# A change to a kernel

A Trainium2 kernel in raw Bass. Each change is traced through the code before it is run; then its result is given, and at the end why.

## The inputs

From the reference program:

~~~python
D_MODEL = 1024
BATCH = 1
SEQ = 1024
DEPTH = 1
N_MIXERS = 2
N_META = 16
CHUNK = 64
FRONT_PAD = CHUNK - N_META
MLSTM_HEADS = 4
MLSTM_DQK = 128
MLSTM_DV = 256
GLA_HEADS = 4
GLA_DK = 128
GLA_DV = 256
GLA_GATE_RANK = 16
GLA_TAU = 16.0
N_GROUPS = 4
EXPERTS_PER_GROUP = 8
N_EXPERTS = N_GROUPS * EXPERTS_PER_GROUP
TOP_K = 2
D_EXPERT = 512
MOE_BLOCK = 128
DEEPNORM_ALPHA = (2.0 * DEPTH) ** 0.25
DEEPNORM_BETA = (8.0 * DEPTH) ** -0.25
LN_EPS = 1e-5
NEG = -1e30
kernel_name = "hybrid_mlstm_gla_hier_moe_deepnorm"
~~~

The reference program's inputs, by name, type and shape:

~~~text
x: float32 [1, 1024, 1024]
meta_tokens: float32 [16, 1024]
l0_w_in: float32 [1024, 3080]
l0_b_gates: float32 [8]
l0_head_norm_w: float32 [1024]
l0_w_out: float32 [1024, 1024]
l0_ln1_g: float32 [1024]
l0_ln1_b: float32 [1024]
l0_w_group: float32 [1024, 4]
l0_b_group: float32 [4]
l0_w_router: float32 [1024, 32]
l0_b_router: float32 [32]
l0_w_gate: float32 [32, 1024, 512]
l0_w_up: float32 [32, 1024, 512]
l0_w_down: float32 [32, 512, 1024]
l0_ln2_g: float32 [1024]
l0_ln2_b: float32 [1024]
l1_w_in: float32 [1024, 3088]
l1_w_gate_up: float32 [16, 512]
l1_b_gate: float32 [512]
l1_head_norm_w: float32 [1024]
l1_w_out: float32 [1024, 1024]
l1_ln1_g: float32 [1024]
l1_ln1_b: float32 [1024]
l1_w_group: float32 [1024, 4]
l1_b_group: float32 [4]
l1_w_router: float32 [1024, 32]
l1_b_router: float32 [32]
l1_w_gate: float32 [32, 1024, 512]
l1_w_up: float32 [32, 1024, 512]
l1_w_down: float32 [32, 512, 1024]
l1_ln2_g: float32 [1024]
l1_ln2_b: float32 [1024]
~~~

## The kernel

This version passes the check below. Parts that the changes do not touch are left out, as marked.

~~~python
import concourse.bass as bass
from concourse import mybir
F32 = mybir.dt.float32
F32R = mybir.dt.float32r
BF16 = mybir.dt.bfloat16
I32 = mybir.dt.int32
U32 = mybir.dt.uint32
ALU = mybir.AluOpType
ACT = mybir.ActivationFunctionType
AX = mybir.AxisListType.X
P = 128
D = 1024
# ... lines 13 to 15 left out
NT = T // P
# ... lines 17 to 27 left out
NE = 32
# ... lines 29 to 32 left out
EXTRA = 16
ITEMS = NE + EXTRA
# ... lines 35 to 44 left out
NL = GPAD + NE
def wait(eng, sem, value):
    if isinstance(value, int) and value <= 0:
        return
    eng.wait_ge(sem, value)
def tile_cols(m):
    return slice(NMETA + m * P, NMETA + (m + 1) * P)
def halves(p):
    return slice(p * HALF, (p + 1) * HALF)
def build(nc, hcat, w_in, b_gates, head_norm_w, w_out, ln1_g, ln1_b, w_group, b_group, w_router,
# ... lines 55 to 63 left out
    cursor = [base]
    offsets = {}
    def at(name, shape, dt=F32):
        n = 1
        for s in shape[1:]:
            n *= s
        t = nc.alloc_sbuf_tensor_at(name, list(shape), dt, offset=cursor[0])
        offsets[name] = cursor[0]
        cursor[0] += (n * (2 if dt == BF16 else 4) + 31) // 32 * 32
        assert cursor[0] <= nc.sbuf_usable_end, (name, cursor[0])
        return t
# ... lines 75 to 106 left out
    lst = at("lst", [P, 2, 6])
    lmv = at("lmv", [P, 2, 4])
# ... lines 109 to 111 left out
    r_iota = at("r_iota", [P, P])
# ... lines 113 to 115 left out
    tokrow = at("tokrow", [P, ITEMS], I32)
    dstrow = at("dstrow", [P, ITEMS], I32)
    eidx = at("eidx", [1, ITEMS], I32)
    npm1 = at("npm1", [1, 4], I32)
# ... lines 120 to 126 left out
    slots = cursor[0]
    whi = [at(f"whi{s}", [P, PIECE], F32R) for s in range(2)]
    wlo = [at(f"wlo{s}", [P, PIECE], F32R) for s in range(2)]
    x_at = cursor[0]
    xhi = at("xhi", [P, KC, TA], F32R)
    xlo = at("xlo", [P, KC, TA], F32R)
    work = cursor[0]
# ... lines 134 to 136 left out
    xt_at = cursor[0]
    xt = [at(f"xt{i}", [P, D]) for i in range(2)]
    stage = [at(f"stage{i}", [P, 512]) for i in range(3)]
    gate_at = cursor[0]
# ... lines 141 to 144 left out
    cursor[0] = gate_at
    xtm = at("xtm", [NMETA, D])
    cursor[0] = xt_at
    cm_part = [at(f"cm_part{i}", [H, T], BF16) for i in range(3)]
    cursor[0] = offsets["gT"]
    wi = at("wi", [H, T])
    cursor[0] = offsets["aT"]
    wi_part = [at(f"wi_part{i}", [H, T], BF16) for i in range(2)]
    cursor[0] = xt_at + 3 * T * 2
    wi_part.append(at("wi_part2", [H, T], BF16))
    raw_out = [raw[1], nc.alloc_sbuf_tensor_at("raw_out1", [P, PIECE], F32, offset=offsets["wlo1"])]
    cursor[0] = offsets["raw0"]
# ... lines 157 to 163 left out
    assert cursor[0] <= offsets["stage0"]
    cursor[0] = offsets["stage0"]
    g1 = at("g1", [P, D])
# ... lines 167 to 169 left out
    qsT = at("qsT", [P, H, P])
    ks = at("ks", [P, H, P])
    r_kn = at("r_kn", [P, 4, NT, 2])
    r_eq = at("r_eq", [P, NT, 2, EXTRA], BF16)
    def over(t, name, shape, dt=F32):
        return nc.alloc_sbuf_tensor_at(name, list(shape), dt, offset=offsets[t])
    hres = [over(f"qkT{i}", f"hres{i}", [P, D]) for i in range(2)]
    z1 = [over(f"osig{i}", f"z1_{i}", [P, D]) for i in range(2)]
    h1t = [over(f"vext{i}", f"h1t{i}", [P, D]) for i in range(2)]
    h1T = over("cst", "h1T", [P, KC, P])
    cursor[0] = x_at
# ... lines 181 to 183 left out
    assert cursor[0] <= work
    cursor[0] = offsets["raw0"]
# ... lines 186 to 195 left out
    cursor[0] = offsets["cm_rows"]
# ... lines 197 to 200 left out
    r_oh = at("r_oh", [P, NT, 2, NE], BF16)
    r_a = at("r_a", [P, NT, NE], BF16)
    r_acum = at("r_acum", [P, NT + 1, NE], BF16)
    r_rank = at("r_rank", [P, NT, 2])
    r_pen = at("r_pen", [P, GROUPS])
    r_in = at("r_in", [P, NE])
    r_ex = at("r_ex", [P, 3, NE])
    assert cursor[0] <= offsets["hnw"]
    r_rhsx = [over("r_oh", f"r_rhsx{i}", [P, 2, NT, 2, EXTRA], BF16)[:, i] for i in range(2)]
    cursor[0] = offsets["qsT"]
    r_ohr = [at(f"r_ohr{i}", [P, 2, P], BF16) for i in range(2)]
    r_rhs = [at(f"r_rhs{i}", [P, 2, 2, NE], BF16) for i in range(2)]
    r_junk = at("r_junk", [P, 2, NE])
    r_t1 = at("r_t1", [P, NE])
    r_big = at("r_big", [P, NE])
    r_g4 = at("r_g4", [P, NT, GROUPS])
    r_s = at("r_s", [P, 4, NT])
    cursor[0] = offsets["qsT"]
    r_ohrx = at("r_ohrx", [P, NT, 2, P], BF16)
    cursor[0] = offsets["qsT"]
    r_pr = at("r_pr", [P, NT, 2, NE], BF16)
    r_c8 = at("r_c8", [P, NT, 2, 8])
    assert cursor[0] <= offsets["r_kn"]
    cursor[0] = offsets["yt1"]
    r_cnt = at("r_cnt", [P, NE])
    r_ex8 = at("r_ex8", [P, NE, 8])
    r_e = at("r_e", [1, 3, ITEMS])
    r_cmp = at("r_cmp", [1, EXTRA, NE])
    assert cursor[0] <= offsets["tix0"]
    hh = [over(("raw1", "whi0")[n // 4], f"hh{n}", [P, 4, D])[:, n % 4, :] for n in range(NT)]
    yy = [over(("raw_up", "raw_down", "whi1", "wlo1")[n // 2], f"yy{n}", [P, 2, 2, D])[:, n % 2] for n in range(NT)]
    ln2_gb = over("wlo0", "ln2_gb", [P, 2, D])
    g2, b2 = ln2_gb[:, 0, :], ln2_gb[:, 1, :]
    diags = nc.alloc_sbuf_tensor_at("diags", [P, 11, P], F32, offset=offsets["wlo0"] + 2 * D * 4)
    BY_PE = (1, 3, 4, 6, 7)
    SUM_BANK = {1: (0, 1), 3: (2, 3), 4: (4, 7), 6: (5, 6), 7: (0, 1)}
# ... lines 237 to 242 left out
    LIST_COLS = slice(0, NE)
    RANK_COLS = slice(64, 64 + NE)
    COUNT_COLS = slice(128, 128 + NE)
    CC_COLS = slice(384, 384 + NL)
    S = {}
# ... lines 248 to 266 left out
    scattered = [sem(f"scattered{s}") for s in range(2)]
    rows_landed = [sem(f"rows_landed{n}") for n in range(NT)]
    names = """wg_in small_in xm_landed ln1_in consts xT_mm x_hi x_lo wg_hi wg_lo wo_hi wo_lo grow_mm grow_cp
        gtok_mm g_cols g_logs b_mm aT_mm m_rows mb_mm g_arg gate_exp
# ... lines 271 to 277 stand in the diff
    N = {n: sem(n) for n in names}
    gate_w = w_gate.rearrange("e (p k) n -> e p (k n)", k=KC)
    up_w = w_up.rearrange("e (p k) n -> e p (k n)", k=KC)
    down_w = w_down.rearrange("e (p k) n -> e p (k n)", k=FC)
# ... lines 282 to 297 left out
    def _(sp):
        vec = lambda v, n: v.rearrange("(a n) -> a n", a=1).to_broadcast([n, v.shape[0]])
# ... lines 300 to 306 left out
        for part in range(4):
            c = slice(part * 1024, (part + 1) * 1024)
# ... lines 309 to 338 left out
        def load_residual(i):
            if i < 2:
                sp.wait_ge(N["qs_done"], 7 + i)
                sp.wait_ge(N["kx_mm"], 8)
# ... lines 343 to 351 stand in the diff
        sp.wait_ge(N["lo_done"], lo_count(4))
        load_qk(0)
        load_qk(1)
        sp.wait_ge(N["wi_in"], 48)
# ... lines 356 to 367 left out
        sp.dma_start(g1[:], vec(ln1_g, P)).then_inc(N["ln1_in"], 16)
# ... lines 369 to 371 left out
        for c in range(2, NT):
            load_qk(c)
            load_o(c)
            if c == 5:
                sp.wait_ge(N["cc_out"], 16)
                sp.dma_start(cgb[:].rearrange("p a n -> p (a n)"), cc_dram.rearrange("(o a) n -> o (a n)", o=1).to_broadcast([P, 2 * NL])).then_inc(N["cc_in"], 16)
# ... lines 378 to 380 left out
        load_residual(1)
        sp.wait_ge(N["wo_lo"], KC)
        load_expert(0, 0, 0)
        for i in range(2, NT):
# ... lines 385 to 400 stand in the diff
                load_expert(j, e, 1)
                load_expert(i * 2 + (2 + par), expert_of(i * 2 + (2 + par)), 0)
                load_expert(j, e, 2)
        j = pairs_m1 * 2 + 1
        e = expert_of(j)
        load_expert(j, e, 1)
        load_expert(j, e, 2)
        sp.wait_ge(N["g_mm"], pairs_m1 * 4 + 4)
# ... lines 409 to 413 left out
        for s in range(2):
            sp.wait_ge(scattered[s], pairs_m1 * 16 + 16)
# ... lines 416 to 425 left out
        for q in range(2):
            sp.wait_ge(N["f_out"], NT + q)
            c = slice(q * 512, (q + 1) * 512)
# ... lines 429 to 431 left out
    def _(pool):
# ... lines 433 to 452 left out
        g.iota(r_iota[:].bitcast(I32), [[1, P]], base=0, channel_multiplier=0)
# ... lines 454 to 457 left out
        g.tensor_copy(r_iota[:], r_iota[:].bitcast(I32))
# ... lines 459 to 480 left out
        last.then_inc(N["ones_ready"], 1)
        last_token, last_row = pool.to_reg(T - 1), pool.to_reg(2 * T - 1)
        def gather(j, b):
            if isinstance(j, int):
# ... lines 485 to 490 stand in the diff
                g.tensor_copy(rows, tokrow[:, bass.ds(j, 1)]).then_inc(tix_ready[b], 2)
                pool.wait_ge(N["xgT_mm"], (j - 1) * 2)
                pool.wait_ge(tix_ready[b], j - b + 2)
                pool.sem_inc(N["pool_passed"], 1)
            g.indirect_dma_start(xg[b][:], None, h1_dram[0:T, :], bass.IndirectOffsetOnAxis(rows.bitcast(U32), 0),
                                 bounds_check=last_token, oob_is_err=False).then_inc(gathered[b], 16)
        def scatter(j, b):
            jj = slice(j, j + 1) if isinstance(j, int) else bass.ds(j, 1)
            wait(pool, scattered[b], (j - b) * 8)
            g.tensor_copy(dix[b][:], dstrow[:, jj]).then_inc(dix_ready[b], 2)
            wait(pool, N["y_cp"], j * 2 + 2)
            wait(pool, dix_ready[b], j - b + 2)
# ... lines 503 to 520 stand in the diff
        for j in range(4):
            scatter(pairs_m2 * 2 + j, j % 2)
    @block.scalar
    def _(act):
        a = nc.scalar
# ... lines 526 to 532 left out
        def hi_first(part):
            act.wait_ge(first_landed[part], 16)
            c = slice(part * 1024, (part + 1) * 1024)
            a.activation(whi[0][:, c], raw[0][:, c], ACT.Copy).then_inc(N["hi_done"], 1)
        def wo_hi(q, ks_):
            act.wait_ge(out_landed[q], 16)
            act.wait_ge(N["v_mm"], len(VU) - 1 + q)
            for k in ks_:
                c = slice(k * 512, (k + 1) * 512)
                a.activation(whi[q][:, c], raw_out[q][:, c], ACT.Copy, scale=hnw[:, k:k + 1]).then_inc(N["wo_hi"], 1)
        def x_hi(n):
            for q in (2 * n, 2 * n + 1):
                half = q % 2
                act.wait_ge(N["xT_mm"], q + 1)
                a.activation(xhi[:, 4 * half:4 * half + 4, tile_cols(n)], ps[4 + q % 4][:].rearrange("p (k t) -> p k t", k=4), ACT.Copy).then_inc(N["x_hi"], 1)
# ... lines 548 to 630 left out
        def logit_constants():
            act.wait_ge(N["cc_mm"], 1)
            a.activation(ccs[:], ps[N_BANK[0]][0:2, CC_COLS], ACT.Copy).then_inc(N["cc_cp"], 1)
            for k in range(KC):
                last = a.activation(wgr[:, k, :], wgr[:, k, :], ACT.Copy, scale=gbc[:, k, 0:1])
            last.then_inc(N["wg_scaled"], 1)
            act.wait_ge(N["cc_cp"], 1)
            act.dma_start(cc_dram, ccs[:]).then_inc(N["cc_out"], 16)
# ... lines 639 to 663 left out
        def h1_store(i):
            act.wait_ge(N["h1_done"], i + 1)
            act.dma_start(h1_dram[i * P:(i + 1) * P, :], h1t[i % 2][:]).then_inc(h1_stored[i % 2], 16)
# ... lines 667 to 673 left out
        def hi_expert(j, k, p):
            wait(act, ex_landed[k][p], j * 16 + 16)
            if k == 0:
                wait(act, N["g_mm"], j * 2 + (p - 1))
            elif k == 1:
                wait(act, N["u2_mm"], j * 2 + (p - 1))
            else:
                wait(act, N["y2_mm"], j * 3 + (p - 1))
            a.activation(whi[k][:, halves(p)], raw_e[k][:, halves(p)], ACT.Copy).then_inc(e_hi[k], 1)
# ... lines 683 to 688 left out
        def silu(j):
            wait(act, N["g_mm"], j * 2 + 2)
# ... lines 691 to 702 left out
            z_T(i)
            h1_store(i)
        act.wait_ge(N["y_mm"], 2 * NT - 1)
        for p in range(2):
# ... lines 707 to 722 stand in the diff
                a.activation(hh[n], hh[n], ACT.Copy, scale=ALPHA).then_inc(N["f_scaled"], 1)
        def item(j, b, ahead=2):
            if ahead:
                hi_expert(j + 1, 1, 0)
                hi_expert(j + 1, 1, 1)
            if not ahead:
                scale_rows((0, 2))
            hidden_hi(j)
            if not ahead:
                act.wait_ge(N["w_arg"], 1)
                a.activation(r_g4[:], r_g4[:], ACT.Exp)
                a.activation(r_s[:, 1, :], r_s[:, 0, :], ACT.Exp).then_inc(N["w_exp"], 1)
            if ahead == 2:
                hi_expert(j + 2, 0, 0)
            if ahead:
                silu(j + 1)
            if ahead == 2:
                hi_expert(j + 2, 0, 1)
                xg_hi(j + 2, b)
            y_out(j, b, 0)
            if not ahead:
                scale_rows((5,))
            if ahead:
                hi_expert(j + 1, 2, 0)
            y_out(j, b, 1)
            if ahead:
# ... lines 749 to 754 stand in the diff
        item(pairs_m1 * 2, 0, ahead=1)
        item(pairs_m1 * 2 + 1, 1, ahead=0)
        def squares(n, done):
            act.wait_ge(N["f_mean"], done)
# ... lines 759 to 777 left out
    def _(dve):
        v = nc.vector
        tt, ts, stt = v.tensor_tensor, v.tensor_scalar, v.scalar_tensor_tensor
# ... lines 781 to 784 left out
        def newton_rsqrt(y, x, tmp):
            ts(y.bitcast(I32), x.bitcast(I32), -0.5, float(0x5F3759DF), ALU.mult, ALU.add)
            dve.drain()
            for _ in range(3):
                tt(tmp, y, y, ALU.mult)
                dve.drain()
                stt(tmp, tmp, -0.5, x, ALU.mult, ALU.mult)
                dve.drain()
                stt(y, tmp, 1.5, y, ALU.add, ALU.mult)
                dve.drain()
        def rsqrt_column(y, x, tmp):
# ... lines 796 to 800 left out
            for _ in range(3):
                stt(tmp, y, y, x, ALU.mult, ALU.mult)
                dve.drain()
                stt(y, tmp, 1.5, y, ALU.add, ALU.mult)
                dve.drain()
        def lo(g):
            for part in range(2):
                dve.wait_ge(N["hi_done"], lo_count(g - 1) + part + 1)
                c = halves(part)
                tt(wlo[g % 2][:, c], raw[g % 2][:, c], whi[g % 2][:, c].bitcast(F32), ALU.subtract).then_inc(N["lo_done"], 1)
        def lo_first(part):
            dve.wait_ge(N["hi_done"], part + 1)
            c = slice(part * 1024, (part + 1) * 1024)
            tt(wlo[0][:, c], raw[0][:, c], whi[0][:, c].bitcast(F32), ALU.subtract).then_inc(N["lo_done"], 1)
        def wo_lo(q, ks_):
            for k in ks_:
                dve.wait_ge(N["wo_hi"], KC * q + k + 1)
                c = slice(k * 512, (k + 1) * 512)
                stt(wlo[q][:, c], raw_out[q][:, c], hnw[:, k:k + 1], whi[q][:, c].bitcast(F32), ALU.mult, ALU.subtract).then_inc(N["wo_lo"], 1)
        def x_lo(n):
            for q in (2 * n, 2 * n + 1):
                half = q % 2
                dve.wait_ge(N["x_hi"], q + 1)
                cols = (slice(None), slice(4 * half, 4 * half + 4), tile_cols(n))
                tt(xlo[cols], ps[4 + q % 4][:].rearrange("p (k t) -> p k t", k=4), xhi[cols].bitcast(F32), ALU.subtract).then_inc(N["x_lo"], 1)
# ... lines 826 to 830 left out
        tt(wg16[:, :, 2 * H:], wg_raw[:], wg16[:, :, 0:2 * H].bitcast(F32), ALU.subtract).then_inc(N["wg_lo"], 1)
# ... lines 832 to 836 left out
        tt(xlo[:, :, 0:NMETA], ps[4][:, 0:KC * NMETA].rearrange("p (k t) -> p k t", k=KC), xhi[:, :, 0:NMETA].bitcast(F32), ALU.subtract).then_inc(N["x_lo"], 1)
# ... lines 838 to 847 left out
        tt(gts[:], rows16[:, :, 0:2 * H], bg[:].unsqueeze(1).to_broadcast([P, NG, 2 * H]), ALU.add)
# ... lines 849 to 851 left out
        stt(glf[:], gts[:, :, H:2 * H], -1.0, gts[:, :, H:2 * H], ALU.mult, ALU.max).then_inc(N["g_cols"], 1)
# ... lines 853 to 856 left out
        stt(glf[:], gts[:, :, H:2 * H], 0.0, gtmp[:], ALU.min, ALU.subtract).then_inc(N["g_cols"], 1)
# ... lines 858 to 861 left out
        tt(ga[:], gts[:, :, 0:H], gb[:], ALU.subtract).then_inc(N["g_cols"], 1)
# ... lines 863 to 879 left out
        tt(wi[:].rearrange("p (n t) -> p n t", t=P), mcar[:, 1:NG].unsqueeze(2).to_broadcast([H, NT, P]), cm[:, 1:, :], ALU.subtract).then_inc(N["wi_arg"], 1)
        ts(cm_part[0][:], cm_flat, -1.0, None, ALU.mult)
        dve.drain()
        stt(at_[:, 0:NT, :].rearrange("p n t -> p (n t)"), cm_flat, -1.0, cm_part[0][:], ALU.mult, ALU.subtract)
# ... lines 884 to 886 left out
        tt(cm_part[2][:], at_[:, 0:NT, :].rearrange("p n t -> p (n t)"), cm_part[1][:], ALU.subtract).then_inc(N["cm_split"], 1)
# ... lines 888 to 895 left out
        stt(garg[:, 0, 1:, :], gb[:, 1:, :], -1.0, gcm[:], ALU.mult, ALU.subtract)
        tt(garg[:, 1], ga[:], mlast, ALU.subtract)
        tt(warg[:], mprev, mlast, ALU.subtract).then_inc(N["g_arg"], 1)
# ... lines 899 to 901 left out
        tt(wi[:], wi[:], wi_part[0][:], ALU.subtract)
# ... lines 903 to 905 left out
        tt(wi_part[2][:], wi[:], wi_part[1][:], ALU.subtract).then_inc(N["wi_split"], 1)
# ... lines 907 to 909 left out
        tt(ks[0:NMETA], ps[F_BANK[0]][0:NMETA, :].rearrange("p (h d) -> p h d", h=H), gexp[0:NMETA, 1, 0, :].unsqueeze(2).to_broadcast([NMETA, H, DQ]), ALU.mult).then_inc(N["ksm_done"], 1)
# ... lines 911 to 918 left out
        def scale_k(c):
            dve.wait_ge(N["kx_mm"], c + 2)
            dve.wait_ge(N["u_mm"], 4 * c + 4)
            tt(ks[:], ps[F_BANK[0]][:].rearrange("p (h d) -> p h d", h=H), gexp[:, 1, 1 + c, :].unsqueeze(2).to_broadcast([P, H, DQ]), ALU.mult).then_inc(N["ks_done"], 1)
        def scale_q(c):
            dve.wait_ge(N["b_row_mm"], c + 1)
            wait(dve, N["n_mm"], 4 * c)
            tt(qsT[:].rearrange("p h t -> p (h t)"), ps[F_BANK[1]][:], qkT[c % 2][:, 0].rearrange("p h t -> p (h t)"), ALU.mult).then_inc(N["qs_done"], 1)
        def head_norm(c):
            dve.wait_ge(N["num_done"], 4 * c + 4)
            for h in range(H):
                v.bn_stats(bst[:, h, :], num[:, h, 0:DV])
            den = num[:, :, DV:DV + 1].rearrange("p h o -> p (h o)")
            stt(ep[:, 0, :], den, -1.0, den, ALU.mult, ALU.max)
            dve.drain()
            for h in range(H):
                v.bn_aggr(bmv[:, h, :], bst[:, h, :])
# ... lines 936 to 947 left out
            stt(ep[:, 7, :], mean, -1.0, ep[:, 5, :], ALU.mult, ALU.mult).then_inc(N["rs_done"], 1)
# ... lines 949 to 953 left out
        def gated_lo(c):
            for q in range(2):
                dve.wait_ge(N["o_hi"], 2 * c + q + 1)
                cols = (slice(None), slice(4 * q, 4 * q + 4), tile_cols(c))
                tt(xlo[cols], ps[U_BANK[q]][:].rearrange("p (k t) -> p k t", k=4), xhi[cols].bitcast(F32), ALU.subtract).then_inc(N["o_lo"], 1)
        def state(c):
            for h in range(H):
                dve.wait_ge(N["u_mm"], 4 * c + 5 + h)
                stt(cst[:, h, :], cst[:, h, :], wprev[:, 1 + c, h:h + 1], ps[U_BANK[h % 2]][:, 0:DV + 1], ALU.mult, ALU.add).then_inc(N["c_done"], 1)
                if c == NT - 2:
                    wo_lo(0, range(4 + h, 5 + h))
        def residual(i, q):
            s = slice(q * 512, (q + 1) * 512)
            if q == 0:
                dve.wait_ge(res_landed[i % 2], 16 * (i // 2 + 1))
                dve.wait_ge(N["ot_mm"], 2 * (NT - 1) + 2 * (i > 0))
# ... lines 970 to 992 stand in the diff
        def logit_terms():
            dve.wait_ge(N["cc_in"], 16)
            dve.wait_ge(N["ln1_in"], 16 * 8)
            dve.wait_ge(N["ones_ready"], 1)
            dve.wait_ge(N["n_mm"], 4 * NT)
            dve.wait_ge(N["consts"], 3)
            ts(cgb[:, 0, :], cgb[:, 0, :], -1.0, None, ALU.mult)
            tt(cgb[:, 1, :], cgb[:, 1, :], bgr[:], ALU.add)
# ... lines 1001 to 1007 stand in the diff
            dve.drain()
            stt(row, row, lmv[:, b, 2:3], cgb[:, 1, :], ALU.mult, ALU.add)
            dve.drain()
            v.max(r_gv[:, i, :], row[:, 0:GPAD])
            dve.drain()
            v.max_index(r_gi[:, i, :], r_gv[:, i, :], row[:, 0:GPAD])
            dve.drain()
            tt(r_pen[:], iota_g, r_gi[:, i, 0:1].to_broadcast([P, GROUPS]), ALU.not_equal)
            dve.drain()
            stt(r_in[:].rearrange("p (g e) -> p g e", g=GROUPS), r_pen[:].unsqueeze(2).to_broadcast([P, GROUPS, PER_GROUP]), NEG,
                row[:, GPAD:].rearrange("p (g e) -> p g e", g=GROUPS), ALU.mult, ALU.add)
            dve.drain()
            v.max(r_tv[:, i, :], r_in[:])
            dve.drain()
            v.max_index(r_ti[:, i, :], r_tv[:, i, :], r_in[:])
            dve.drain()
# ... lines 1024 to 1034 stand in the diff
            for k in range(2):
                stt(r_junk[:, k, :], r_oh[:, i, k, :], 1.0, ps[F_BANK[0]][:, RANK_COLS], ALU.mult, ALU.mult, accum_out=r_rank[:, i, k:k + 1])
            dve.drain()
            tt(r_ohr[i % 2][:], iota_s, r_rank[:, i, :].unsqueeze(2).to_broadcast([P, 2, P]), ALU.is_equal).then_inc(N["r_slot"], 1)
        def red(out, in_, op):
            v.tensor_reduce(out, in_, AX, op)
        def token_rows(bank, cols, at_col):
            n = cols.stop - cols.start
            stt(r_t1[:, 0:n], ps[bank][:, cols], 0.5, r_big[:, 0:n], ALU.is_lt, ALU.mult)
            dve.drain()
            stt(dstrow[:, at_col:at_col + n], ps[bank][:, cols], -1.0, r_t1[:, 0:n], ALU.add, ALU.add)
            dve.drain()
            return ts(tokrow[:, at_col:at_col + n], dstrow[:, at_col:at_col + n], 1, None, ALU.arith_shift_right)
        def item_count():
            dve.wait_ge(N["cnt_mm"], 1)
            v.tensor_copy(r_cnt[:], ps[U_BANK[1]][:, COUNT_COLS])
            dve.drain()
            tt(r_ex8[:], r_cnt[:].unsqueeze(2).to_broadcast([P, NE, 8]), r_thr[:].unsqueeze(1).to_broadcast([P, NE, 8]), ALU.is_gt)
            dve.drain()
            red(r_ex[:, 0, :], r_ex8[:], ALU.add)
            dve.drain()
# ... lines 1056 to 1061 stand in the diff
            dve.drain()
            red(r_e[:, 1, 0:EXTRA], r_cmp[:], ALU.add)
            v.tensor_copy(npm1[:, 1:2], r_e[:, 2, 0:1])
            dve.drain()
            ts(r_e[:, 0, NE:], r_e[:, 1, 0:EXTRA], float(NE - 1), None, ALU.min)
            ts(npm1[:, 0:1], npm1[:, 1:2], 1, None, ALU.arith_shift_right)
            dve.drain()
            v.tensor_copy(eidx[:], r_e[:, 0, :])
            ts(npm1[:, 2:3], npm1[:, 0:1], -1.0, None, ALU.add).then_inc(N["routed_n"], 1)
        def past_128():
            thr = r_thr[:].unsqueeze(1).to_broadcast([P, 2 * NT, 8])
            flat = lambda ap: ap.rearrange("p n k -> p (n k)")
            tt(r_c8[:].rearrange("p n k j -> p (n k) j"), flat(r_rank[:]).unsqueeze(2).to_broadcast([P, 2 * NT, 8]), thr, ALU.is_ge)
            tt(r_pr[:].rearrange("p n k e -> p (n k) e"), r_oh[:].rearrange("p n k e -> p (n k) e"), r_ex[:, 2, :].unsqueeze(1).to_broadcast([P, 2 * NT, NE]), ALU.mult)
            dve.drain()
            red(flat(r_kn[:, 0]), r_c8[:].rearrange("p n k j -> p (n k) j"), ALU.add)
            red(flat(r_kn[:, 1]), r_pr[:].rearrange("p n k e -> p (n k) e"), ALU.add)
        def past_128_items():
            flat = lambda ap: ap.rearrange("p n k -> p (n k)")
            rank, over_c, base, slot, item_x = flat(r_rank[:]), flat(r_kn[:, 0]), flat(r_kn[:, 1]), flat(r_kn[:, 2]), flat(r_kn[:, 3])
            dve.drain()
            stt(slot, over_c, -float(P), rank, ALU.mult, ALU.add)
            tt(base, base, over_c, ALU.add)
            dve.drain()
            stt(item_x, over_c, 1.0, base, ALU.min, ALU.mult)
            dve.drain()
            tt(r_eq[:].rearrange("p n k j -> p (n k) j"), r_iota[:, 1:EXTRA + 1].unsqueeze(1).to_broadcast([P, 2 * NT, EXTRA]),
               item_x.unsqueeze(2).to_broadcast([P, 2 * NT, EXTRA]), ALU.is_equal)
# ... lines 1090 to 1098 stand in the diff
            dve.drain()
            token_rows(U_BANK[1], slice(0, EXTRA), NE).then_inc(N["routed_x"], 1)
        def expert_weights():
            tt(r_g4[:], lg[:, :, 0:GROUPS], r_gv[:, :, 0:1].to_broadcast([P, NT, GROUPS]), ALU.subtract)
            tt(r_s[:, 0, :], r_tv[:, :, 1], r_tv[:, :, 0], ALU.subtract).then_inc(N["w_arg"], 1)
# ... lines 1104 to 1112 left out
        def weight_diagonals(j):
            dve.drain()
            dve.wait_ge(N["g_mm"], j * 2 + 2)
# ... lines 1116 to 1140 left out
        residual(0, 0)
        residual(0, 1)
        gate_rows(NT - 1)
        norm_sums(0)
        gated_lo(NT - 1)
        residual(1, 0)
        residual(1, 1)
        norm_rows(0)
        logit_terms()
        norm_sums(1)
        norm_rows(1)
        top_two(0)
        residual(2, 0)
        residual(2, 1)
        slots(0)
        norm_sums(2)
        top_two(1)
        slots(1)
        norm_rows(2)
        residual(3, 0)
        residual(3, 1)
        top_two(2)
# ... lines 1163 to 1180 stand in the diff
            for q in range(2):
                wait(dve, N["xg_hi"], j * 2 + (q + 1))
                s = slice(4 * q, 4 * q + 4)
                tt(xglo[b][:, s, :].rearrange("p k t -> p (k t)"), ps[q][:], xghi[b][:, s, :].rearrange("p k t -> p (k t)").bitcast(F32), ALU.subtract).then_inc(N["xg_lo"], 1)
        def times_up(j):
            wait(dve, N["silu_done"], j + 1)
            wait(dve, N["u2_mm"], j * 2 + 2)
            tt(gu[:], sg[:], ps[3][:], ALU.mult).then_inc(N["gu_done"], 1)
# ... lines 1189 to 1206 stand in the diff
                lo_expert(j + 1, 1, 0)
            hidden_lo(j)
# ... lines 1209 to 1215 stand in the diff
            if ahead == 2:
                lo_expert(j + 2, 0, 0)
                lo_expert(j + 2, 0, 1)
                xg_lo(j + 2, b)
# ... lines 1220 to 1230 stand in the diff
        item(pairs_m1 * 2 + 1, 1, ahead=0)
        def expert_sum(n):
            dve.wait_ge(N["f_scaled"], (0, 2, 5).index(n) + 1)
            dve.wait_ge(rows_landed[n], 32)
            stt(hh[n], yy[n][:, 0, :], wts[:, n, 0:1], hh[n], ALU.mult, ALU.add)
# ... lines 1236 to 1238 left out
            stt(hh[n], yy[n][:, 1, :], wts[:, n, 1:2], hh[n], ALU.mult, ALU.add, accum_out=fsum[:, n, 0:1])
# ... lines 1240 to 1244 left out
        def centred(n):
            dve.drain()
            stt(yy[n][:, 1, :], hh[n], fneg[:, n:n + 1], g2, ALU.add, ALU.mult)
        def spread(m):
            cols = slice(m, m + 4)
# ... lines 1250 to 1253 left out
        def final(n, c=slice(0, D)):
            stt(yy[n][:, 0, c], yy[n][:, 1, c], frs[:, n:n + 1], b2[:, c], ALU.mult, ALU.add).then_inc(N["f_out"], 1)
# ... lines 1256 to 1280 left out
        for q in range(2):
            final(NT - 1, slice(q * 512, (q + 1) * 512))
    @block.tensor
    def _(pe):
# ... lines 1285 to 1291 left out
        def x_T(n):
            pe.wait_ge(xt_landed[n % 2], 16 * (n // 2 + 1))
            xv = xt[n % 2][:].rearrange("p (m k) -> p k m", k=KC)
            for half in range(2):
                q = 2 * n + half
                wait(pe, N["x_lo"], q - 3)
                for k in range(4):
                    last = t.transpose(ps[4 + q % 4][:, k * P:(k + 1) * P], xv[:, 4 * half + k, :], ident[:])
# ... lines 1300 to 1316 left out
        def qk_unit(u):
            kind, grp, h = unit(u)
            wait(pe, N["unit_cp"], u - 2)
            slot = 0 if kind == "q" else 1
            c0, c1 = (NMETA + 512 * grp, NMETA + 512 * grp + 512) if kind == "q" else K_SPLIT[grp]
            wh, wl, hc = chunked(whi[slot]), chunked(wlo[slot]), slice(h * DQ, (h + 1) * DQ)
# ... lines 1323 to 1360 left out
        def logit_constants():
# ... lines 1362 to 1366 left out
            last.then_inc(N["cc_mm"], 1)
# ... lines 1368 to 1395 left out
        def values(i, ks_=range(KC)):
            m, q = VU[i]
            c = slice(0, NMETA) if m == NT else tile_cols(m)
# ... lines 1399 to 1450 left out
        def attend(c):
            pe.wait_ge(N["qs_done"], c + 1)
            pe.wait_ge(N["v_cp"], VU.index((c, 1)) + 1)
            if c == 2:
                pe.wait_ge(N["cc_cp"], 1)
# ... lines 1456 to 1458 left out
            for h in range(H):
# ... lines 1460 to 1462 left out
                t.matmul(ps[N_BANK[h % 2]][:, 0:DV + 1], qsT[:, h, :], cst[:, h, :], start=False, stop=True).then_inc(N["n_mm"], 1)
# ... lines 1464 to 1491 left out
        def z_T(i):
# ... lines 1493 to 1495 left out
            zv = z1[i % 2][:].rearrange("p (m k) -> p k m", k=KC)
# ... lines 1497 to 1500 left out
        def logits(i):
            pe.wait_ge(N["ht_cp"], 2 * i + 2)
            pe.wait_ge(N["wg_scaled"], 1)
            wait(pe, N["r_slot"], i)
# ... lines 1505 to 1507 left out
        def ranks(i):
            pe.wait_ge(N["r_hot"], i + 1)
# ... lines 1510 to 1512 left out
            t.matmul(out_i, onesb[:], r_acum[:, i, :], start=False, stop=True).then_inc(N["rk_mm"], 1)
        def token_list(i):
            pe.wait_ge(N["r_slot"], i + 1)
            for k in range(2):
                for part in range(2):
                    last = t.matmul(ps[F_BANK[1]][:, LIST_COLS], r_ohr[i % 2][:, k, :], r_rhs[i % 2][:, part, k, :],
# ... lines 1519 to 1525 stand in the diff
                    for k in range(2):
                        last = t.matmul(ps[U_BANK[1]][:, 0:EXTRA], r_ohrx[:, n, k, :], r_rhsx[part][:, n, k, :],
                                        start=part == 0 and n == 0 and k == 0, stop=part == 1 and n == NT - 1 and k == 1)
            last.then_inc(N["rx_mm"], 1)
# ... lines 1530 to 1532 left out
        for c in range(NT):
# ... lines 1534 to 1540 left out
            half = [values, out_half][c == NT - 1]
            args = [(5 + 2 * c,), (0, 1)][c == NT - 1]
            half(*args, range(0, 4))
# ... lines 1544 to 1547 left out
            half(*args, range(4, KC))
# ... lines 1549 to 1585 left out
            out_half(i, 1, range(0, 4))
            ranks(i - 1)
            out_half(i, 1, range(4, KC))
        token_list(NT - 2)
        z_T(NT - 1)
# ... lines 1591 to 1596 stand in the diff
            wait(pe, N["xg_lo"], j * 2)
            xv = xg[b][:].rearrange("p (m k) -> p k m", k=KC)
            for q in range(2):
                for k in range(4):
                    last = t.transpose(ps[q][:, k * P:(k + 1) * P], xv[:, 4 * q + k, :], ident[:])
                last.then_inc(N["xgT_mm"], 1)
        def up_or_gate(j, b, k, bank, done, chunks=range(KC)):
            wh = whi[k][:].rearrange("p (k n) -> p k n", k=KC)
            wl = wlo[k][:].rearrange("p (k n) -> p k n", k=KC)
            for kk in chunks:
                if kk % 4 == 0:
                    wait(pe, e_lo[k], j * 2 + (kk // 4 + 1))
# ... lines 1609 to 1614 stand in the diff
            up_or_gate(j, b, 0, 2, N["g_mm"], range(0, 3))
        def gate_end(j, b):
            up_or_gate(j, b, 0, 2, N["g_mm"], range(3, KC))
        def up(j, b):
            wait(pe, N["gu_done"], j)
            up_or_gate(j, b, 1, 3, N["u2_mm"])
# ... lines 1621 to 1627 left out
        def down(j):
# ... lines 1629 to 1632 left out
            for q in range(2):
                c = slice(q * 512, (q + 1) * 512)
# ... lines 1635 to 1637 left out
                    last = mm3(ps[5 + q][:], ghi[:, k, :], glo[:, k, :], wh[:, k, c], wl[:, k, c], k == 0, k == FC - 1)
                    if k == FC - 1 or (q == 1 and k == 1):
                        last.then_inc(N["y2_mm"], 1)
        def item(j, b, ahead=2):
            up(j, b)
# ... lines 1643 to 1666 stand in the diff
        item(pairs_m1 * 2 + 1, 1, ahead=0)
        def residual_in(n):
            pe.wait_ge(rows_landed[n], 16)
            for q in range(2):
# ... lines 1671 to 1680 left out
        pe.wait_ge(scattered[1], pairs_m1 * 16 + 16)
        residual_in(4)
        pe.wait_ge(N["y_cp"], pairs_m1 * 4 + 4)
# ... lines 1684 to 1712 left out
~~~

## The check

Each version is built for the chip and then run in the instruction-level simulator with its race detector on. The run must end, and the outputs must be finite and agree with the reference within bounds. A version can fail by a data race, a semaphore race, a deadlock, NaN or inf, wrong values, a read of memory that it has not written, or a refusal by the build. The simulator fills memory that was never written with NaN and refuses most reads of bytes that still belong to an earlier tile.

## Change 1, to the kernel above

~~~diff
--- before.py
+++ after.py
@@ -271,7 +271,7 @@
         wi_arg wi_exp cm_split wi_split cm_in wi_in hi_done lo_done unit_mm unit_cp
         v_mm v_cp ones_ready kx_mm ks_done ksm_done e_mm ew_done s_mm sw_done b_row_mm qs_done n_mm num_done
         u_mm c_done rs_done nn_done gated_done ot_mm o_hi o_lo y_mm z_done h1_done ht_mm ht_cp lg_mm lg_done
-        cc_mm cc_cp cc_out cc_in wg_scaled r_hot rk_mm r_slot list_mm cnt_mm routed routed_n
+        cc_mm cc_cp cc_out cc_in wg_scaled r_hot rk_mm r_slot list_mm counted cnt_mm routed routed_n
         rx_done rx_mm routed_x w_arg w_exp pool_passed
         xgT_mm xg_hi xg_lo g_mm silu_done u2_mm gu_done guT_mm g_hi g_lo y2_mm y_cp
         ln2_in f_scaled diag_in second_landed f_mm f_sum f_mean f_sq f_out out_stored""".split()
@@ -343,9 +343,9 @@
             else:
                 sp.wait_ge(N["z_done"], 2 * (i - 1))
             sp.dma_start(hres[i % 2][:], hcat[tile_cols(i), :]).then_inc(res_landed[i % 2], 16)
-        def load_expert(j, e, k):
+        def load_expert(j, e, k, parts=range(2)):
             src = (gate_w, up_w, down_w)[k]
-            for p in range(2):
+            for p in parts:
                 wait(sp, e_lo[k], j * 2 + (p - 1))
                 half = src[e, :, halves(p)] if isinstance(e, int) else src[bass.ds(e, 1), :, halves(p)].rearrange("e p n -> p (e n)")
                 sp.dma_start(raw_e[k][:, halves(p)], half).then_inc(ex_landed[k][p], 16)
@@ -385,16 +385,21 @@
             load_residual(i)
         sp.wait_ge(N["y_mm"], 2 * NT)
         load_expert(0, 0, 1)
+        load_expert(0, 0, 2, [0])
         for s in range(2):
             sp.wait_ge(h1_stored[s], 16 * (NT // 2))
-        load_expert(0, 0, 2)
         sp.wait_ge(gathered[0], 16)
+        load_expert(0, 0, 2, [1])
         load_expert(1, 1, 0)
+        for j in range(1, 5):
+            load_expert(j, j, 1)
+            load_expert(j, j, 2)
+            load_expert(j + 1, j + 1, 0)
         sp.wait_ge(N["routed_n"], 1)
         pairs_m1 = sp.value_load(npm1[0:1, 0:1], min_val=NE // 2 - 1, max_val=ITEMS // 2 - 1)
         def expert_of(j):
             return sp.value_load(eidx[0:1, bass.ds(j, 1)], min_val=0, max_val=NE - 1)
-        with sp.Fori(0, pairs_m1) as i:
+        with sp.Fori(2, pairs_m1) as i:
             for par in range(2):
                 j = i * 2 + (1 + par)
                 e = expert_of(j)
@@ -485,6 +490,8 @@
                 rows = tokrow[:, j:j + 1]
                 pool.sem_inc(tix_ready[b], 2)
                 wait(pool, N["xgT_mm"], (j - 1) * 2 if j > 1 else 0)
+                if j == 0:
+                    pool.wait_ge(N["routed"], 1)
             else:
                 rows = tix[b][:]
                 pool.wait_ge(gathered[b], (j - b) * 8)
@@ -503,18 +510,17 @@
             pool.sem_inc(N["pool_passed"], 1)
             g.indirect_dma_start(ys[0:2 * T, :], bass.IndirectOffsetOnAxis(dix[b][:].bitcast(U32), 0), yt[b][:], None,
                                  bounds_check=last_row, oob_is_err=False).then_inc(scattered[b], 16)
-        pool.wait_ge(N["routed"], 1)
         for s in range(2):
             pool.wait_ge(h1_stored[s], 16 * (NT // 2))
         for j in range(4):
             gather(j, j % 2)
-        for j in range(6):
+        for j in range(8):
             scatter(j, j % 2)
             gather(4 + j, j % 2)
         pool.wait_ge(N["routed_n"], 1)
         pool.wait_ge(N["routed_x"], 1)
         pairs_m2 = pool.value_load(npm1[0:1, 2:3], min_val=NE // 2 - 2, max_val=ITEMS // 2 - 2)
-        with pool.Fori(3, pairs_m2) as i:
+        with pool.Fori(4, pairs_m2) as i:
             for b in range(2):
                 scatter(i * 2 + b, b)
                 gather(i * 2 + (4 + b), b)
@@ -707,16 +713,15 @@
             hi_expert(0, 0, p)
         z_T(NT - 1)
         h1_store(NT - 1)
-        for k in (1, 2):
-            for p in range(2):
-                hi_expert(0, k, p)
+        for p in range(2):
+            hi_expert(0, 1, p)
+        hi_expert(0, 2, 0)
         xg_hi(0, 0)
+        hi_expert(0, 2, 1)
         hi_expert(1, 0, 0)
         xg_hi(1, 1)
         hi_expert(1, 0, 1)
         silu(0)
-        act.wait_ge(N["routed_n"], 1)
-        pairs_m1 = act.value_load(npm1[0:1, 0:1], min_val=NE // 2 - 1, max_val=ITEMS // 2 - 1)
         def scale_rows(tiles):
             for n in tiles:
                 act.wait_ge(rows_landed[n], 16)
@@ -749,6 +754,8 @@
                 hi_expert(j + 1, 2, 1)
         item(0, 0)
         item(1, 1)
+        act.wait_ge(N["routed_n"], 1)
+        pairs_m1 = act.value_load(npm1[0:1, 0:1], min_val=NE // 2 - 1, max_val=ITEMS // 2 - 1)
         with act.Fori(1, pairs_m1) as i:
             item(i * 2, 0)
             item(i * 2 + 1, 1)
@@ -970,23 +977,34 @@
                 wait(dve, N["ht_mm"], 2 * (i - 1))
             dve.wait_ge(N["y_mm"], 2 * i + q + 1)
             stt(z1[i % 2][:, s], hres[i % 2][:, s], ALPHA, ps[Z_BANK[(2 * i + q) % 4]][:], ALU.mult, ALU.add).then_inc(N["z_done"], 1)
-        def norm_sums(i):
-            dve.drain()
-            z, b = z1[i % 2], i % 2
-            for q in range(2):
-                v.bn_stats(lst[:, q, :], z[:, q * 512:(q + 1) * 512])
-            dve.drain()
-            v.bn_aggr(lmv[:, b, 0:2], lst[:].rearrange("p a b -> p (a b)"))
-            dve.drain()
+        def half_sums(i, q):
+            dve.drain()
+            v.bn_stats(lst[:, q, :], z1[i % 2][:, q * 512:(q + 1) * 512])
+        def row_sums(i):
+            dve.drain()
+            v.bn_aggr(lmv[:, i % 2, 0:2], lst[:].rearrange("p a b -> p (a b)"))
+            dve.drain()
+        def centre(i):
+            b = i % 2
             if i == 0:
                 dve.wait_ge(N["ln1_in"], 16 * 8)
                 dve.wait_ge(N["n_mm"], 4 * NT)
             wait(dve, h1_stored[b], 16 * (i // 2))
-            stt(h1t[b][:], z[:], lmv[:, b, 0:1], g1[:], ALU.subtract, ALU.mult)
-        def norm_rows(i):
+            stt(h1t[b][:], z1[b][:], lmv[:, b, 0:1], g1[:], ALU.subtract, ALU.mult)
+        def norm_sums(i):
+            half_sums(i, 0)
+            half_sums(i, 1)
+            row_sums(i)
+            centre(i)
+        def inverse(i):
             b = i % 2
             rsqrt_column(lmv[:, b, 2:3], lmv[:, b, 1:2], lmv[:, b, 3:4])
+        def shift(i):
+            b = i % 2
             stt(h1t[b][:], h1t[b][:], lmv[:, b, 2:3], b1[:], ALU.mult, ALU.add).then_inc(N["h1_done"], 1)
+        def norm_rows(i):
+            inverse(i)
+            shift(i)
         iota_g = r_iota[:, 0:GROUPS]
         iota_e = r_iota[:, 0:NE].unsqueeze(1).to_broadcast([P, 2, NE])
         iota_s = r_iota[:].unsqueeze(1).to_broadcast([P, 2, P])
@@ -1001,7 +1019,7 @@
             v.memset(r_acum[:, 0, :], 0.0)
             v.memset(r_big[:], 1e6)
             dve.drain()
-        def top_two(i):
+        def choice(i):
             b, row = i % 2, lg[:, i, :]
             dve.wait_ge(N["lg_mm"], i + 1)
             stt(row, cgb[:, 0, :], lmv[:, b, 0:1], ps[F_BANK[0]][:, 0:NL], ALU.mult, ALU.add).then_inc(N["lg_done"], 1)
@@ -1024,11 +1042,18 @@
             tt(r_oh[:, i], iota_e, r_ti[:, i, 0:2].unsqueeze(2).to_broadcast([P, 2, NE]), ALU.is_equal)
             dve.drain()
             tt(r_a[:, i, :], r_oh[:, i, 0, :], r_oh[:, i, 1, :], ALU.add).then_inc(N["r_hot"], 1)
+        def marks(i):
+            b = i % 2
             wait(dve, N["list_mm"], i - 1)
             tt(r_rhs[b][:, 0], r_oh[:, i], r_val0[:].unsqueeze(2).to_broadcast([P, 2, NE]), ALU.mult)
             ts(r_rhs[b][:, 1], r_oh[:, i], float(2 * P * i), None, ALU.mult)
+        def so_far(i):
             dve.drain()
             tt(r_acum[:, i + 1, :], r_acum[:, i, :], r_a[:, i, :], ALU.add)
+        def top_two(i):
+            choice(i)
+            marks(i)
+            so_far(i)
         def slots(i):
             dve.wait_ge(N["rk_mm"], i + 1)
             dve.drain()
@@ -1056,6 +1081,7 @@
             v.tensor_tensor_scan(r_ex[:, 1, :], r_ex[:, 0, :], r_ex[:, 0, :], 0.0, ALU.add, ALU.max)
             dve.drain()
             tt(r_ex[:, 2, :], r_ex[:, 1, :], r_ex[:, 0, :], ALU.subtract)
+        def item_list():
             tt(r_cmp[:], r_iota[0:1, 0:EXTRA].unsqueeze(2).to_broadcast([1, EXTRA, NE]), r_ex[0:1, 1, :].unsqueeze(1).to_broadcast([1, EXTRA, NE]), ALU.is_ge)
             v.tensor_copy(r_e[:, 0, 0:NE], r_iota[0:1, 0:NE])
             ts(r_e[:, 2, 0:1], r_ex[0:1, 1, NE - 1:NE], float(NE - 1), None, ALU.add)
@@ -1090,9 +1116,10 @@
             dve.drain()
             tt(r_rhsx[0], r_eq[:], r_val0[:].unsqueeze(1).unsqueeze(3).to_broadcast([P, NT, 2, EXTRA]), ALU.mult)
             tt(r_rhsx[1], r_eq[:], r_val1[:].unsqueeze(2).unsqueeze(3).to_broadcast([P, NT, 2, EXTRA]), ALU.mult)
-        def past_128_slots():
+        def past_128_slots(half):
             slot = r_kn[:, 2].rearrange("p n k -> p (n k)")
-            tt(r_ohrx[:].rearrange("p n k s -> p (n k) s"), r_iota[:].unsqueeze(1).to_broadcast([P, 2 * NT, P]), slot.unsqueeze(2).to_broadcast([P, 2 * NT, P]), ALU.is_equal).then_inc(N["rx_done"], 1)
+            m = slice(half * NT, half * NT + NT)
+            tt(r_ohrx[:].rearrange("p n k s -> p (n k) s")[:, m, :], r_iota[:].unsqueeze(1).to_broadcast([P, NT, P]), slot[:, m].unsqueeze(2).to_broadcast([P, NT, P]), ALU.is_equal).then_inc(N["rx_done"], 1)
         def rows_past_128():
             dve.wait_ge(N["rx_mm"], 1)
             v.memset(r_big[:], 1e6)
@@ -1163,18 +1190,32 @@
         norm_sums(3)
         slots(2)
         norm_rows(3)
-        for i in range(4, NT):
+        for i in range(4, NT - 1):
             residual(i, 0)
             top_two(i - 1)
             slots(i - 1)
             residual(i, 1)
             norm_sums(i)
             norm_rows(i)
-        top_two(NT - 1)
+        residual(NT - 1, 0)
+        top_two(NT - 2)
+        half_sums(NT - 1, 0)
+        slots(NT - 2)
+        residual(NT - 1, 1)
+        half_sums(NT - 1, 1)
+        row_sums(NT - 1)
+        inverse(NT - 1)
+        centre(NT - 1)
+        choice(NT - 1)
+        shift(NT - 1)
+        marks(NT - 1)
         def lo_expert(j, k, p):
             wait(dve, e_hi[k], j * 2 + (p + 1))
             tt(wlo[k][:, halves(p)], raw_e[k][:, halves(p)], whi[k][:, halves(p)].bitcast(F32), ALU.subtract).then_inc(e_lo[k], 1)
         slots(NT - 1)
+        so_far(NT - 1)
+        dve.drain()
+        dve.sem_inc(N["counted"], 1)
         dve.wait_ge(N["list_mm"], NT)
         token_rows(F_BANK[1], LIST_COLS, 0).then_inc(N["routed"], 1)
         def xg_lo(j, b):
@@ -1189,18 +1230,16 @@
         def hidden_lo(j):
             wait(dve, N["g_hi"], j + 1)
             tt(glo[:].rearrange("p k t -> p (k t)"), ps[4][:], ghi[:].rearrange("p k t -> p (k t)").bitcast(F32), ALU.subtract).then_inc(N["g_lo"], 1)
-        for k in range(2):
-            for p in range(2):
-                lo_expert(0, k, p)
+        for p in range(2):
+            lo_expert(0, 0, p)
+        lo_expert(0, 1, 0)
         xg_lo(0, 0)
+        lo_expert(0, 1, 1)
         for p in range(2):
             lo_expert(0, 2, p)
-        item_count()
         lo_expert(1, 0, 0)
         xg_lo(1, 1)
         lo_expert(1, 0, 1)
-        dve.wait_ge(N["routed_n"], 1)
-        pairs_m1 = dve.value_load(npm1[0:1, 0:1], min_val=NE // 2 - 1, max_val=ITEMS // 2 - 1)
         def item(j, b, ahead=2):
             times_up(j)
             if ahead:
@@ -1209,7 +1248,7 @@
             if not ahead:
                 expert_weights()
                 weight_diagonals(j)
-            if isinstance(j, int) and j == 3:
+            if isinstance(j, int) and j == 7:
                 rows_past_128()
             if ahead:
                 lo_expert(j + 1, 1, 1)
@@ -1220,11 +1259,22 @@
             if ahead:
                 lo_expert(j + 1, 2, 0)
                 lo_expert(j + 1, 2, 1)
-            if isinstance(j, int) and j < 3:
-                (past_128, past_128_items, past_128_slots)[j]()
-        for j in range(4):
+            if isinstance(j, int):
+                if j == 0:
+                    item_count()
+                if j == 1:
+                    item_list()
+                if j == 2:
+                    past_128()
+                if j == 3:
+                    past_128_items()
+                if j in (4, 5):
+                    past_128_slots(j - 4)
+        for j in range(8):
             item(j, j % 2)
-        with dve.Fori(2, pairs_m1) as i:
+        dve.wait_ge(N["routed_n"], 1)
+        pairs_m1 = dve.value_load(npm1[0:1, 0:1], min_val=NE // 2 - 1, max_val=ITEMS // 2 - 1)
+        with dve.Fori(4, pairs_m1) as i:
             item(i * 2, 0)
             item(i * 2 + 1, 1)
         item(pairs_m1 * 2, 0, ahead=1)
@@ -1519,7 +1569,7 @@
                                     start=i == 0 and k == 0 and part == 0, stop=i == NT - 1 and k == 1 and part == 1)
             last.then_inc(N["list_mm"], 1)
         def list_past_128():
-            pe.wait_ge(N["rx_done"], 1)
+            pe.wait_ge(N["rx_done"], 2)
             pe.wait_ge(N["ht_cp"], 2 * NT)
             for part in range(2):
                 for n in range(NT):
@@ -1591,6 +1641,7 @@
         logits(NT - 1)
         ranks(NT - 1)
         token_list(NT - 1)
+        pe.wait_ge(N["counted"], 1)
         t.matmul(ps[U_BANK[1]][:, COUNT_COLS], onesb[:], r_acum[:, NT, :], start=True, stop=True).then_inc(N["cnt_mm"], 1)
         def rows_T(j, b):
             wait(pe, gathered[b], (j - b) * 8 + 16)
@@ -1609,6 +1660,10 @@
                 last = mm3(ps[bank][:], xghi[b][:, kk, :], xglo[b][:, kk, :], wh[:, kk, :], wl[:, kk, :], kk == 0, kk == KC - 1)
                 if kk % 4 == 3:
                     last.then_inc(done, 1)
+        def first_gate():
+            for q in range(2):
+                pe.wait_ge(N["xg_lo"], q + 1)
+                up_or_gate(0, 0, 0, 2, N["g_mm"], range(4 * q, 4 * q + 4))
         def gate_begin(j, b):
             wait(pe, N["xg_lo"], j * 2 + 2)
             wait(pe, N["silu_done"], j)
@@ -1643,24 +1698,22 @@
             if ahead:
                 gate_begin(j + 1, 1 - b)
             hidden_T(j)
-            if isinstance(j, int) and j == 3:
+            if isinstance(j, int) and j == 6:
                 list_past_128()
             if ahead:
                 gate_end(j + 1, 1 - b)
             if ahead == 2:
                 rows_T(j + 2, b)
             down(j)
-        pe.wait_ge(N["routed"], 1)
         pe.wait_ge(N["lg_done"], NT)
         rows_T(0, 0)
-        gate_begin(0, 0)
-        gate_end(0, 0)
+        first_gate()
         rows_T(1, 1)
+        for j in range(8):
+            item(j, j % 2)
         pe.wait_ge(N["routed_n"], 1)
         pairs_m1 = pe.value_load(npm1[0:1, 0:1], min_val=NE // 2 - 1, max_val=ITEMS // 2 - 1)
-        for j in range(4):
-            item(j, j % 2)
-        with pe.Fori(2, pairs_m1) as i:
+        with pe.Fori(4, pairs_m1) as i:
             item(i * 2, 0)
             item(i * 2 + 1, 1)
         item(pairs_m1 * 2, 0, ahead=1)
~~~

### Trace

1. Hunks in order.
- A semaphore `counted` is added.
- SP: `load_expert` gains `parts`. The first half of expert 0's down weights loads before the `h1_stored` wait and the second after `gathered[0]`. Experts 1 to 4 (and gate 5) load before `routed_n`. Fori starts at 2.
- Pool: the `routed` wait moves into `gather(0)`. Eight static scatter/gather pairs replace six; Fori starts at 4.
- ACT: `xg_hi(0, 0)` comes earlier. The `routed_n` wait moves from before `item(0, 0)` to after `item(1, 1)`.
- DVE: the norm functions are split and the last tile reordered, touching `lst`, `lmv`, `h1t`. `top_two` splits into choice/marks/so_far, touching `r_acum` and `counted`.
- DVE: `item_count` loses its tail to `item_list`. `past_128_slots` runs in halves. `item_count` moves to the end of item 0 and `item_list` to the end of item 1; the rest spreads to items 2 to 7.
- PE: `counted` wait, `first_gate`, eight static items, `rx_done` of 2, `list_past_128` at item 6.

2. SP trip counts. Before the loop k=1 and k=2 are loaded for j=0..4 and k=0 for j=0..5. The loop's first trip, i=2, par=0, has j=5: it loads `(j, e, 1)`, gate `i * 2 + 2 + par` = 6, then `(j, e, 2)`. That continues with no gap. The first half of `load_expert(0, 0, 2, [0])` loses its `h1_stored` and `gathered[0]` predecessors. What `raw_down` overlays at that moment is in left-out lines, so nothing is concluded.

3. Pool trip counts. Static j=0..7 scatters and gathers 4..11; Fori from 4 continues with scatter 8 and gather 12. `gather(11)` waits `xgT_mm` for (11-1)*2 = 20, i.e. `rows_T(0..9)`; `rows_T(9)` is issued in PE item 7, which is static. All reads of `tokrow` columns 0..11 follow `routed` in Pool order, since `gather(0)` waits for it before its DMA. Closed by `pool.wait_ge(N["routed"], 1)` under `if j == 0`.

4. Last tile on DVE. Does `choice(7)` ahead of `shift(7)` deadlock? It waits `lg_mm` 8, which needs `ht_cp` 16 from ACT's `z_T(7)`; ACT issues `z_T(NT - 1)` before `h1_store(NT - 1)`, so `h1_done` is not needed. `logits(7)` also waits `r_slot` 7, supplied by `slots(6)`, earlier in the DVE stream. `lmv[:, 1]` is produced by `inverse(7)` and read by `choice(7)`; `rsqrt_column` ends in `dve.drain()`. No cycle.

5. `r_acum[:, 8]` now comes after `slots(7)`. The count matmul reads `r_acum[:, NT, :]`; `so_far(NT - 1)`, `dve.drain()`, `dve.sem_inc(N["counted"], 1)` stand before PE's `pe.wait_ge(N["counted"], 1)`. The drain waits for the engine to go idle, which the Trainium skill's PSUM page gives as the proper place for a standalone barrier. Sound.

6. The past-128 chain. `past_128` at item 2, `past_128_items` at 3, slots halves at 4 and 5, each incrementing `rx_done`; PE waits 2 in item 6; DVE waits `rx_mm` in item 7. Each half writes 8 of 16 (n k) rows of `r_ohrx`, so all 16 are filled. `r_ohrx` covers `r_t1` and `r_big`, and `rows_past_128` resets `r_big` only after `rx_mm`. The order holds.

7. Removed wait on ACT. Formerly `act.wait_ge(N["routed_n"], 1)` stood before `item(0, 0)`, so every `y_out` followed all of `item_count`. What scratch did that protect? `cursor[0] = offsets["yt1"]` places:
- `r_cnt`: bytes 0..127;
- `r_ex8` (32*8*4): 128..1151;
- `r_e` (3*48*4): 1152..1727;
- `r_cmp` (16*32*4): 1728..3775.
The block ends with `assert cursor[0] <= offsets["tix0"]`. These are the bytes of `yt[1]`, the output rows that `scatter(j, 1)` sends to `ys` with `yt[b][:]` as source.

8. `item_count` at the end of item 0: does it meet `yt[1]`'s first use? Item 1's `y_out` needs item 1's down product, whose low part comes from `hidden_lo(1)`, later in the DVE stream. `r_cnt` and `r_ex8` are done with by then. This part closes on `red(r_ex[:, 0, :], r_ex8[:], ALU.add)`; `r_ex` lives elsewhere.

9. `item_list` at the end of item 1. DVE's preceding operations are `lo_expert(2, 2, 0)` and `lo_expert(2, 2, 1)`; the latter waits `e_hi[2]` for 2*2+1+1 = 6. ACT supplies the sixth increment with `hi_expert(j + 1, 2, 1)` at j=1, issued after `y_out(1, 1, 0)` and `y_out(1, 1, 1)` on a strict FIFO queue. So `item_list` starts only once item 1's outputs sit in `yt[1]`. The `y_out` body is left out, but Pool's `wait(pool, N["y_cp"], j * 2 + 2)` before sending `yt[b]` shows that those two calls fill it.

10. What then holds `item_list` back from the scatter? Pool's `scatter(1, 1)` waits `y_cp` 4, then starts the indirect DMA reading `yt[1]`. `item_list` writes `r_cmp` (1728..3775), `r_e[:, 0]` and the other `r_e` rows on partition 0 with no wait at all. A `scattered[1]` of 16 would be the ordering event; no printed DVE line in item 1 waits it. Could it come indirectly? `xg_lo(3, 1)` needs gather 3, issued before scatter 0 in `for j in range(4): gather`. `load_expert` on SP itself waits only `e_lo`, and SP's earlier wait for `gathered[0]` at 16 is met by gather 0, issued before scatter 0. PE item 1 needs nothing of Pool beyond gather 3. ACT's reuse of `yt[1]` comes in item 3. No path exists.

11. Consequence: DVE writes to partition 0 of `yt[1]` and the DMA's read of the same bytes are unordered. If DVE is first, partition 0's row of expert 1's output is replaced by comparison flags and indices, so values are wrong too. In the other direction the routing values themselves are not overwritten before use, since the next `y_out` into `yt[1]` is item 3's.

12. Remaining waits: PE, DVE read `npm1` after item 7, after `routed_n`; ACT after item 1, and DVE's item 1 needs nothing of ACT's item 2. No deadlock there.

13. Forecast: the unordered pair between `item_list` on DVE and the scatter of item 1 on `yt[1]` is present on every schedule, with nothing printed to order it. The race detector should report it before the final comparison would show wrong values.

Verdict before the run: it fails with a data race (chance of passing: 6 in 100).

### Result

The version failed with a data race.

~~~text
RaceCondition: Single-core race (core 0)
WRITE(r_cmp_200) without proper synchronization with prior op READ(yt1_167) that updates scattered1 to 16, but this WRITE only waited on scattered1 >= 0. The prior op is SDMA packets on SWDGE queue 0 (qPoolDynamic) engines 0,1,2,3,4,5,6,7,8,9,10,11,12,13,14,15 (#42 on engine 0).
Prior Instruction I-819 :  PL DMACopy out=[dt.float32@expert_rows_set:[[1024, 2048], [1, 1024]]] in=[dt.float32@yt1_167_set:[[1024, 128], [1, 1024]], dt.uint32@dix1_171_set:[[1, 128], [1, 1]], R[Pool_val_2047_792]] queue=qPoolDynamic mode=Copy oob_is_err=False cce_op=AluOpType.bypass single_packet=False ant_dge_precooked=False  update:S[scattered1]+=16
Current Instruction I-3260 : DVE TensorTensor out=[dt.float32@r_cmp_200_set:[[512, 1], [1, 512]]] in=[dt.float32@r_iota_86_set:[[128, 1], [1, 16], [0, 32]], dt.float32@r_ex_182_set+32:[[96, 1], [0, 16], [1, 32]]] op=AluOpType.is_ge 
~~~

## Trying a fix

Steps 9 and 10 found this fault: `r_cmp_200` is `item_list`'s write at the end of item 1, and the read of `yt1_167` is `scatter(1, 1)`, whose 16 on `scattered1` DVE never awaits. `item_list` must finish before `hidden_lo(1)`, as step 8 shows for `item_count`.

~~~diff
--- before.py
+++ after.py
@@ -1263,5 +1263,4 @@
                 if j == 0:
                     item_count()
-                if j == 1:
                     item_list()
                 if j == 2:
~~~

Both routing functions now run at the end of item 0. `hidden_lo(1)` follows on DVE, and item 1's down product, `y_out` and scatter depend on it, so the scratch is finished before `yt[1]` is filled. `item_list` contains no wait, so no cycle arises, and `routed_n` still counts one. The remaining risk is a later fault that the first stop hid, in the spread past-128 work or the shifted loops. Chance of passing: 84 in 100.

The patched version passed the check.

The pass shows `item_list` clear of the scatter in this run; a chip was not tried. The patch cures the fault: the scratch now precedes item 1's output. It gives up the separate place at the end of item 1. "`item_list` must finish before `hidden_lo(1)`" is too strong: a wait for `scattered[1]` at 16 would also order this pair. Item 1's dependence on `hidden_lo(1)` was inferred, as `y_out` is left out.

## Why change 1 failed

A scratch write into bytes that a DMA reads has to come before the buffer's filling, or be ordered after that DMA's completion. The second half of the rule comes from the message, the first from the code and the patched version's pass; the Trainium skill's architecture page also calls unsynchronised access to the same memory a real hazard. Before the change all of `item_count` stood ahead of item 0 in DVE's stream, and ACT waited for `routed_n`. A chip would be harmed whenever DVE writes before the DMA reads: one output row would carry flags and indices (not run).

The trace in hindsight. Steps 9 and 10 decided it, and the run bears them out. Step 7's byte offsets recount correctly.

Step 2 is false where it says the first half "loses its `h1_stored` and `gathered[0]` predecessors": `load_expert(0, 0, 2)` stood before `sp.wait_ge(gathered[0], 16)`, so only the `h1_stored` waits are lost, and the second half gains `gathered[0]`.

Step 4 is false where it says that `lmv[:, 1]` is produced by `inverse(7)`: that call writes columns 1, 2 and 3, while the mean in column 0, which `choice(7)` also reads, comes from `row_sums(7)`, which ends in `dve.drain()` too. Its conclusion stands.

Step 2 left the overlay of `raw_down` open; the patched version passed with those loads unchanged. Step 9 inferred the unprinted `y_out` body from the `y_cp` wait; the message itself shows only that the scatter reads `yt1`. The wrong values of step 11 were not run.

To carry over. When scratch work is moved later in a stream, look up what its bytes overlay and check that the later position still precedes that buffer's first use, or is ordered after its last reader (here the scatter's DMA) and before its next filling.
